# A change to a kernel

A Trainium2 kernel in raw Bass. Each change is traced through the code before it is run; then its result is given, and at the end why.

## The inputs

From the reference program:

~~~python
D_MODEL = 1024
BATCH = 1
SEQ = 512
DEPTH = 1
DEC_BATCH = 8
DEC_SEQ = 8
PAST_LEN = 1024
PAGE_SIZE = 128
N_META = 16
HEAD_DIM = 64
N_HEADS = D_MODEL // 128
N_KV = N_HEADS // 4
Q_PER_KV = N_HEADS // N_KV
WINDOW = 128
ATT_BLOCK = 128
GLA_HEADS = 4
GLA_DK = D_MODEL // 2
GLA_DV = D_MODEL
GLA_HK = GLA_DK // GLA_HEADS
GLA_HV = GLA_DV // GLA_HEADS
GLA_RANK = 16
GLA_TAU = 16.0
GLA_CHUNK = 64
N_GROUPS = 4
EXP_PER_GROUP = 8
N_EXPERTS = N_GROUPS * EXP_PER_GROUP
TOP_K = 2
D_EXPERT = D_MODEL // 4
DN_ALPHA = (2.0 * DEPTH) ** 0.25
DN_BETA = (8.0 * DEPTH) ** -0.25
EPS = 1e-5
IN_WIDTHS = (N_HEADS * HEAD_DIM, N_KV * HEAD_DIM, N_KV * HEAD_DIM, GLA_DK, GLA_DK, GLA_DV, GLA_RANK, GLA_DV, 2 * D_MODEL)
kernel_name = "hybrid_swa_gla_hmoe_decoder_step"
~~~

The reference program's inputs, by name, type and shape:

~~~text
x_prompt: float32 [1, 512, 1024]
x_sample: float32 [8, 8, 1024]
state_swa_k: float32 [1, 8, 128, 2, 64]
state_swa_v: float32 [1, 8, 128, 2, 64]
state_gla: float32 [1, 8, 4, 128, 256]
meta_tokens: float32 [16, 1024]
ln_emb_g: float32 [1024]
ln_emb_b: float32 [1024]
w_in: float32 [1, 1024, 5904]
b_gate: float32 [1, 2048]
attn_sink: float32 [1, 8]
w_alpha2: float32 [1, 16, 512]
b_alpha: float32 [1, 512]
gla_norm_g: float32 [1, 1024]
w_attn_br: float32 [1, 512, 1024]
w_gla_br: float32 [1, 1024, 1024]
w_out: float32 [1, 1024, 1024]
ln1_g: float32 [1, 1024]
ln1_b: float32 [1, 1024]
w_router_group: float32 [1, 1024, 4]
b_router_group: float32 [1, 4]
w_router_expert: float32 [1, 1024, 32]
b_router_expert: float32 [1, 32]
w_exp_gate: float32 [1, 32, 1024, 256]
w_exp_up: float32 [1, 32, 1024, 256]
w_exp_down: float32 [1, 32, 256, 1024]
ln2_g: float32 [1, 1024]
ln2_b: float32 [1, 1024]
~~~

## The kernel

This version passes the check below. Parts that the changes do not touch are left out, as marked.

~~~python
import concourse.bass as bass
from concourse import mybir
from contextlib import ExitStack
P = 128
D = 1024
KC = D // P
SEQ, NB_S, T_S, N_META = 512, 8, 8, 16
NS = NB_S * T_S
TQ = SEQ + NS
T = TQ + N_META
TILES = 5
ROWS = [P, P, P, P, NS]
ROWS_ALL = [P, P, P, P, NS + N_META]
HQ = TQ // 2
HA = T // 2
HEADS, N_KV, HD, WINDOW = 8, 2, 64, 128
GH, HK, HV = 4, 128, 256
CH = 64
NCH = SEQ // CH
RANK = 16
N_EXP, N_GRP, EPG, F = 32, 4, 8, 256
EPS = 1e-5
ALPHA = 2.0 ** 0.25
C_Q, C_K, C_V, C_GQ, C_GK, C_GV, C_GA, C_GR, C_GATE = 0, 512, 640, 768, 1280, 1792, 2816, 2832, 3856
MAX_PAIRS = 33
# ... lines 26 to 43 stand in the diff
VEC = {}
_at = 0
# ... lines 46 to 54 left out
def job_order():
# ... lines 56 to 84 left out
    for g in range(GH):
# ... lines 86 to 94 left out
        o += [(("sU", g, x), "V") for x in SU_ORDER]
    o += [(("gr", t, x), "A") for t in (3, 7) for x in range(2)]
    o += [(("yT", i, x), "V") for i in range(TILES) for x in range(2)]
# ... lines 98 to 106 stand in the diff
            o.append((("mix", 1, i), "V"))
        if i:
            o += [(("h1T", i - 1, 0), "A"), (("h1T", i - 1, 1), "V" if i == TILES else "A")]
    o.append((("rt", TILES - 1), "V"))
# ... lines 111 to 118 left out
def layout():
    at = {}
# ... lines 121 to 124 left out
        at[n] = top
        top += -(-w * 4 // 32) * 32
    at["end"] = top
    def inside(base, items):
        x = at[base]
        for n, w in items:
            at[n] = x
            x += -(-w * 4 // 32) * 32
        return x
# ... lines 134 to 151 left out
    at["wgu2"] = mid + 2 * GU + 2 * DN
    at["wd2"] = at["wgu2"] + GU
    assert at["wd2"] + DN <= at["yaT"]
    at["wgu3"], at["wd3"], at["wd4"] = at["ring"], at["ring"] + GU, at["ring"] + GU + DN
# ... lines 156 to 169 stand in the diff
    ALU, ACT, AX = mybir.AluOpType, mybir.ActivationFunctionType, mybir.AxisListType
# ... lines 171 to 174 left out
    for eng in "AV":
# ... lines 176 to 182 left out
    with ctx:
# ... lines 184 to 186 left out
        def sb(name, shape, dt=f32):
            n = 1
            for x in shape[1:]:
                n *= x
            views.append(name)
            ap = nc.alloc_sbuf_tensor_at(f"{name}_{len(views)}", [P, n], dt, offset=arena_base + AT[name])[:, :]
            if len(shape) == 3:
                ap = ap.rearrange("p (a b) -> p a b", b=shape[2])
            if len(shape) == 4:
                ap = ap.rearrange("p (a b c) -> p a b c", b=shape[2], c=shape[3])
            return ap
        def rounded(name, shape):
            return sb(name, shape, f32r)
        def sem(name):
            return ctx.enter_context(nc.semaphore(name))
        const = sb("const", [P, CONST_W])
        vec = sb("vec", [P, VEC_W])
        def cst(n):
            return const[:, CONST[n][0]:CONST[n][0] + CONST[n][1]]
# ... lines 206 to 208 left out
        bias = cst("bias").rearrange("p (h k c) -> p h k c", h=4, k=2)
        sbias = cst("sbias").rearrange("p (k c) -> p k c", k=2)
        lng, lnb = sb("lng", [P, D]), sb("lnb", [P, D])
        wrt = sb("wrt", [P, KC, 36])
        small = sb("small", [P, 256])
        ring = sb("ring", [P, RING + 2, SLOT])
        hx = sb("osb", [P, KC, T])
        ring_r = rounded("ring", [P, RING + 2, SLOT])
        hT_hi, hT_lo = rounded("hT", [P, KC, T]), rounded("osb", [P, KC, T])
        lo_r, lo_ln = rounded("hlo_r", [P, 5, T]), rounded("hlo_ln", [P, 3, T])
        gq, gk = sb("gq", [P, GH, TQ]), sb("gk", [P, GH, T])
        gq_flat = sb("gq", [P, GH * TQ])
        sg = sb("gq", [P, 8, TQ])
        gv = sb("gv", [P, TILES, D])
        yg_hi, yg_lo = rounded("gv", [P, 8, TQ]), rounded("gq", [P, 8, TQ])
        h, osb, mixT = sb("gv", [P, TILES, D]), sb("osb", [P, TILES, D]), sb("osb", [P, 8, TQ])
# ... lines 225 to 232 left out
        S, PT = sb("S", [P, 3, 512]), sb("PT", [P, 3, 4 * P])
        sbk, sbv, kbT = sb("sbk", [P, 8, P]), sb("sbv", [P, 8, P]), sb("kbT", [P, 8, P])
        stat = sb("stat", [P, 3, 16])
        kem, am = sb("kem", [P, 2, 5, P]), sb("am", [P, 2, 4 * P + NS])
        Sp, s0, kes = sb("Sp", [P, 9, 256]), sb("s0", [P, 8, 256]), sb("kes", [P, 8, P])
# ... lines 238 to 243 stand in the diff
        mv = small[:, 204:214].rearrange("p (i c) -> p i c", c=2)
        rstd = small[:, 214:224]
        epsc = small[:, 224:226]
        wgu = [[sb(f"wgu{2 * n + a}", [P, 2, KC, F]) for a in range(2)] for n in range(NSLOT)]
        wd = [[sb(f"wd{2 * n + a}", [P, 2, D]) for a in range(2)] for n in range(NSLOT)]
        Xg, XT, Yt = sb("Xg", [P, NX, D]), sb("XT", [P, KC, P]), sb("Yt", [P, NY, D])
        sil, act_, aT = sb("sil", [P, F]), sb("act", [P, F]), sb("aT", [P, 2, P])
        rowhot, onepair = sb("rowhot", [P, 10, P]), sb("onepair", [P, 10, 3, COLS])
# ... lines 252 to 258 stand in the diff
        wsel = ctx.enter_context(nc.sbuf_tensor("wsel", [P, 1], f32))
        rs_off = [0]
        rs_base = sb("rs", [P, 4 * TQ])
# ... lines 262 to 266 left out
        R = {}
# ... lines 268 to 273 left out
        psum = [ctx.enter_context(nc.psum_tensor(f"bank{n}", [P, 512], f32)) for n in range(NBANK)]
        last_bank = psum[NBANK - 1]
        def bank(key):
            return psum[INDEX[key] % NBANK]
        h_d = nc.dram_tensor("h_spill", [TILES * P, D], f32, kind="Internal").ap()
        h1_d = nc.dram_tensor("h1_rows", [TQ, D], f32, kind="Internal").ap()
        y_d = nc.dram_tensor("first_rows", [TQ, D], f32, kind="Internal").ap()
# ... lines 281 to 287 left out
        ln_in = sem("ln_in")
        wchunk = [sem(f"wchunk{n}") for n in range(RING)]
        psum_full = sem("psum_full")
        act_drained = sem("act_drained")
        dve_drained = sem("dve_drained")
# ... lines 293 to 307 left out
        yg_split = sem("yg_split")
# ... lines 309 to 314 stand in the diff
        dec_ready = sem("dec_ready")
        exp_ready = sem("exp_ready")
        qk_ready = sem("qk_ready")
# ... lines 318 to 323 stand in the diff
        s0_in = sem("s0_in")
# ... lines 325 to 333 left out
        h1_stored = sem("h1_stored")
# ... lines 335 to 347 left out
        gathered = [sem(f"gathered{n}") for n in range(NX)]
        y_sent = [sem(f"y_sent{n}") for n in range(NY)]
        idx_ready = sem("idx_ready")
        x_scaled, dn_half = sem("x_scaled"), sem("dn_half")
# ... lines 352 to 354 left out
        w_ready = sem("w_ready")
# ... lines 356 to 362 stand in the diff
        block = ctx.enter_context(nc.Block())
        def wait_job(eng, key):
            eng.wait_ge(act_drained if DRAINER[key] == "A" else dve_drained, DRAINS[key])
        def wait_inputs(eng):
            for i in range(TILES):
                eng.wait_ge(x_in[i], 32 if i == TILES - 1 else 16)
        def wait_full(eng, key):
            eng.wait_ge(psum_full, INDEX[key] + 1)
        def chunk_parts(n):
            slot = ring[:, PLACE[CHUNKS.index(n) % RING], :]
            w_in = A["w_in"][0].rearrange("(k p) n -> p k n", p=P)
            place = slot.rearrange("p (k n) -> p k n", n=256)
# ... lines 375 to 378 left out
            if n == "ga":
                place = slot[:, 0:KC * RANK].rearrange("p (k n) -> p k n", n=RANK)
                return place, [(place, w_in[:, :, C_GA:C_GA + RANK])]
            cols = {"kv": C_K, "gq": C_GQ, "gk": C_GK, "gv": C_GV, "gatesA": C_GATE, "gatesB": C_GATE + D}
# ... lines 383 to 394 left out
        def flat(n):
            w = KC * RANK if n == "ga" else 4 * 256 if n[:3] == "brA" else SLOT
            c, high = PLACE[CHUNKS.index(n) % RING], PLACE[RING + CHUNKS.index(n) % 2]
            return ring[:, c, 0:w], ring_r[:, c, 0:w], ring_r[:, high, 0:w]
        def parts(n):
            w = RANK if n == "ga" else 256
            _, low, high = flat(n)
# ... lines 402 to 420 stand in the diff
            eng.wait_ge(wchunk[c % RING], 16 * total)
        @block.sync
        def _(sp):
            def wo_half_in(x):
                w = A["w_out"][0].rearrange("(k p) n -> p k n", p=P)[:, :, 512 * x:512 * x + 512]
                for i in range(2):
                    sp.dma_start(wo_places[x][i].rearrange("p (k n) -> p k n", n=512), w[:, 4 * i:4 * i + 4, :])\
                      .then_inc(wo_in[x], 16)
            sp.dma_start(const[:, 0:384], A["const"][:, 0:384]).then_inc(const_in, 16)
            sp.dma_start(vec, A["vec"]).then_inc(const_in, 16)
            for c, n in enumerate(CHUNKS):
                if c == 0:
                    sp.wait_ge(x_in[2], 16)
                if c == 2:
                    wait_inputs(sp)
                if c >= RING:
                    wait_full(sp, LAST_USE[c - RING][1])
                for place, src in chunk_parts(n)[1]:
                    sp.dma_start(place, src).then_inc(wchunk[c % RING], 16)
                if n == "q1":
                    sp.dma_start(const[:, 384:CONST_W], A["const"][:, 384:CONST_W]).then_inc(tables_in, 16)
            wait_full(sp, ("gB", 7, 1))
            wo_half_in(0)
            wait_full(sp, ("bA", 7, 1))
            wo_half_in(1)
            def gate_up_in(e, n, a):
                for half, w in enumerate(("w_exp_gate", "w_exp_up")):
                    sp.dma_start(wgu[n][a][:, half], A[w][0][e, :, :].rearrange("e (p k) f -> p (e k) f", p=P))\
                      .then_inc(wg_in[n], 16)
            def down_in(e, n, a):
                sp.dma_start(wd[n][a][:, :, :], A["w_exp_down"][0][e, :, :].rearrange("e (p k) n -> p (e k) n", p=P))\
                  .then_inc(wd_in[n], 16)
            def expert(g, a):
# ... lines 454 to 471 stand in the diff
                n, k = use(g, NSLOT)
                sp.wait_ge(gu_full[n], k)
                for a in range(2):
                    gate_up_in(experts[a], n, a)
            def pair_down_in(g, experts):
                n, k = use(g, NSLOT)
                sp.wait_ge(dn_full[n], k)
# ... lines 479 to 485 left out
            sp.wait_ge(list_ready, 1)
            pairs = sp.value_load(lst[0:1, 128:129], min_val=FIXED + 1, max_val=MAX_PAIRS)
            with sp.Fori(FIXED, pairs) as g:
                both = [bass.ds(sp.value_load(lst[0:1, bass.ds(g * 2 + a, 1)], min_val=0, max_val=N_EXP - 1), 1)
# ... lines 490 to 495 stand in the diff
            pool.dma_start(w2[:, :], A["w_alpha2"][0]).then_inc(w2_in, 16)
            pool.dma_start(lng, A["ln_emb_g"].partition_broadcast(P)).then_inc(ln_in, 16)
            pool.dma_start(lnb, A["ln_emb_b"].partition_broadcast(P)).then_inc(ln_in, 16)
            for i in range(TILES):
                cols = slice(i * P, i * P + ROWS_ALL[i])
# ... lines 501 to 505 left out
            for b in range(2):
                k, vv = (("state_swa_k", 5), ("state_swa_v", 6))[b]
                s_in = A[k][0]
                pool.dma_start(O[vv][0][:, 0:WINDOW - T_S], s_in[:, T_S:WINDOW]).then_inc(out_done, 16)
                OUTS[0] += 1
            pool.dma_start(y_d[0:SEQ, :], A["x_prompt"][0]).then_inc(y_set, 16)
            pool.dma_start(y_d[SEQ:TQ, :], A["x_sample"].rearrange("b t d -> (b t) d")).then_inc(y_set, 16)
# ... lines 513 to 551 left out
            pool.dma_start(lng, A["ln2_g"][0].partition_broadcast(P)).then_inc(ln_in, 16)
            pool.dma_start(lnb, A["ln2_b"][0].partition_broadcast(P)).then_inc(ln_in, 16)
            pool.wait_ge(h1_stored, 16 * TILES)
            pool.wait_ge(y_set, 32)
            pool.wait_ge(tb_ready, 1)
            def hold(g):
                if not isinstance(g, int):
                    pool.sem_inc(pool_held, 1)
            def gather(g, rows):
                n, _ = x_place(g)
                pool.indirect_dma_start(out=Xg[:, n, :], out_offset=None, in_=h1_d[:, :],
                                        in_offset=bass.IndirectOffsetOnAxis(ap=rows, axis=0),
                                        bounds_check=TQ - 1, oob_is_err=False).then_inc(gathered[n], 16)
            def send(g, rows):
# ... lines 566 to 568 left out
                pool.indirect_dma_start(out=y_d[:, :], out_offset=bass.IndirectOffsetOnAxis(ap=rows, axis=0),
                                        in_=Yt[:, n, :], in_offset=None,
                                        bounds_check=TQ - 1, oob_is_err=False).then_inc(y_sent[n], 16)
            def previous(g, rows):
# ... lines 573 to 593 stand in the diff
            for g in range(FIXED):
                send(g, tbi[:, 1, g:g + 1])
                if g + NX <= FIXED:
# ... lines 597 to 624 stand in the diff
        @block.scalar
        def _(act):
            chain = [0]
            def link(ins):
                chain[0] += 1
                ins.then_inc(act_chain, 1)
                act.wait_ge(act_chain, chain[0])
# ... lines 632 to 644 left out
            def sums(i):
# ... lines 646 to 649 left out
                link(act.activation(gq_flat[0:r, 0:D], h[0:r, i, :], ACT.Square, bias=mv[0:r, i, 0:1],
                                    accum_out=mv[0:r, i, 1:2]))
# ... lines 652 to 665 left out
            def turned(i):
                r = ROWS_ALL[i]
                cols = slice(i * P, i * P + r)
# ... lines 669 to 746 left out
            for u in range(n + 2):
                if u < n:
# ... lines 749 to 757 left out
                    else:
                        pv = S[:, u % 3, 0:136]
# ... lines 760 to 792 left out
            for g in range(GH):
# ... lines 794 to 807 left out
                for i in range(5):
# ... lines 809 to 812 left out
                    ins = act.activation(junk[0:r, :], osb[0:r, i, g * HV:g * HV + HV], ACT.Square,
                                         accum_out=ss[0:r, 4 * i + g:4 * i + g + 1])
# ... lines 815 to 821 left out
            for i in range(TILES):
                cols = slice(i * P, i * P + ROWS[i])
                wait_job(act, ("yT", i, 1))
                act.activation(yg_hi[:, :, cols], sg[:, :, cols], ACT.Copy).then_inc(yg_high, 1)
            act.wait_ge(sp_out, 16 * GH)
            act.wait_ge(s0_out, 16 * GH)
            act.activation(ya_hi, yaT, ACT.Copy).then_inc(ya_high, 1)
            for y in range(4):
                if y:
                    high(f"gatesB{y}")
                for name, dst, o in (("gA", sgA, 0), ("gB", sgB, 8)):
                    for n in range(4):
                        m, x = 2 * y + n // 2, n % 2
                        if y:
                            wait_job(act, ("bB", m - 2, x))
                        drain((name, m, x), dst[:, n, :], bank((name, m, x))[:, 0:HQ], func=ACT.Sigmoid,
                              bias=vc("bgate")[:, o + m:o + m + 1])
# ... lines 839 to 844 stand in the diff
                    for x in range(2 if i < TILES else 0):
# ... lines 846 to 859 left out
            def drain_xt(g):
# ... lines 861 to 864 left out
                act.activation(xv, xv, ACT.Copy, scale=ALPHA / 2).then_inc(x_scaled, 1)
# ... lines 866 to 871 left out
            def drain_at(g):
                act.wait_ge(at_full, g + 1)
                act.activation(aT, psum[4][:, 0:F].rearrange("p (k c) -> p k c", k=2), ACT.Copy).then_inc(at_done, 1)
            def step(ins, g, n):
                ins.then_inc(z_step, 1)
                act.wait_ge(z_step, 5 * g - 5 + n)
            def squares(g):
# ... lines 879 to 885 stand in the diff
                step(act.activation(epsc[:, 1:2], epsc[:, 0:1], ACT.Silu), g, 5)
# ... lines 887 to 889 left out
            for g in range(FIXED):
                if g + 1 < FIXED:
                    silu(g + 1)
# ... lines 893 to 900 stand in the diff
                silu(g)
                drain_at(g)
                squares(g)
                drain_xt(g + 1)
        @block.vector
        def _(dve):
            chain = [0]
            def link(ins):
                chain[0] += 1
                ins.then_inc(dve_chain, 1)
                dve.wait_ge(dve_chain, chain[0])
            def half_statistics(buf, i, r, x):
                link(dve.bn_stats(bst[0:r, i, 6 * x:6 * x + 6], buf[0:r, i, 512 * x:512 * x + 512]))
# ... lines 914 to 946 left out
            def turned(i):
                r = ROWS_ALL[i]
                wait_full(dve, ("hT", i, 1))
                cols = slice(i * P, i * P + r)
                for k in range(4):
                    ins = dve.tensor_scalar(hx[:, 4 + k, cols], bank(("hT", i, 1))[:, k * P:k * P + r],
                                            vc("embg")[:, 4 + k:5 + k], vc("embb")[:, 4 + k:5 + k], ALU.mult, ALU.add)
# ... lines 954 to 1017 left out
                        dve.scalar_tensor_tensor(c, bank(key)[:, 0:w], HK ** -0.5 if n == "gq" else 1.0, c, ALU.mult,
                                                 ALU.mult).then_inc(dve_drained, 1)
# ... lines 1020 to 1164 left out
            for i in range(TILES):
                r = ROWS[i]
                for x in range(2):
# ... lines 1168 to 1170 left out
                    dve.tensor_tensor(sv, bank(key)[:, :].rearrange("p (k c) -> p k c", k=4)[:, :, 0:r], sv, ALU.mult)\
                       .then_inc(dve_drained, 1)
            for i in range(TILES):
                cols = slice(i * P, i * P + ROWS[i])
                dve.wait_ge(yg_high, i + 1)
# ... lines 1176 to 1181 stand in the diff
                for n in range(4):
                    key = ("bA", 2 * y + n // 2, n % 2)
                    wait_full(dve, key)
                    wait_job(dve, ("gA", 2 * y + n // 2, n % 2))
# ... lines 1186 to 1191 stand in the diff
                    wait_full(dve, key)
                    wait_job(dve, ("gB", m, x))
                    wait_job(dve, ("bA", m, x))
                    link(dve.tensor_tensor(sgB[:, n, :], bank(key)[:, 0:HQ], sgB[:, n, :], ALU.mult))
                    dve.tensor_tensor(mixT[:, m, x * HQ:x * HQ + HQ], sgA[:, n, :], sgB[:, n, :], ALU.add)\
# ... lines 1197 to 1202 stand in the diff
            link(dve.memset(R["lg"], 0.0))
            dve.wait_ge(h_back, 16 * TILES)
            dve.wait_ge(ln_in, 64)
            def logits(i):
                r = ROWS[i]
                key = ("rt", i)
# ... lines 1209 to 1226 stand in the diff
                else:
                    normalise(1, h1, i, r).then_inc(h1_normal, 1)
                    logits(3)
# ... lines 1230 to 1234 left out
                    ins.then_inc(dve_drained, 1)
                link(dve.tensor_tensor(h1[0:r, i, :], h1[0:r, i, :], lng[0:r, :], ALU.mult))
                dve.tensor_tensor(h1[0:r, i, :], h1[0:r, i, :], lnb[0:r, :], ALU.add).then_inc(h1_ready, 1)
            logits(4)
            wait_job(dve, ("rt", 4))
# ... lines 1240 to 1282 left out
            dve.tensor_scalar(R["cnt"], bank(key)[:, 0:32], 1.0, 0.5, ALU.max, ALU.subtract).then_inc(dve_drained, 1)
# ... lines 1284 to 1292 left out
            link(dve.scalar_tensor_tensor(v3("V", 32), pos, 63.5, R["nt"].rearrange("p (i e) -> p i e", i=1)
                                          .broadcast_to([P, TILES, 32]), ALU.is_gt, ALU.mult))
            dve.tensor_tensor(v3("V", 32), v3("V", 32), pos, ALU.add).then_inc(dve_drained, 1)
# ... lines 1296 to 1300 left out
            link(dve.tensor_scalar(R["pair"], R["slot"], 63.5, 1.0 / P, ALU.subtract, ALU.mult))
            link(dve.tensor_scalar(R["pair"], R["pair"], ROUND, ROUND, ALU.add, ALU.subtract))
            link(dve.scalar_tensor_tensor(R["p10"], R["pair"], -float(P), R["slot"], ALU.mult, ALU.add))
# ... lines 1304 to 1310 stand in the diff
            pair_values(0).then_inc(hot_ready, 1)
# ... lines 1312 to 1314 left out
            link(ins)
# ... lines 1316 to 1322 stand in the diff
            link(dve.tensor_reduce(R["gsum"], v3("eg", 4), AX.X, ALU.add))
# ... lines 1324 to 1330 left out
            dve.tensor_scalar(R["eg1"], R["eg1"], cst("plow"), float(N_EXP - 1), ALU.add, ALU.min).then_inc(ids_ready, 1)
# ... lines 1332 to 1335 left out
            rows, second, prompt = (R["t320"][:, a * COLS:b * COLS] for a, b in ((0, 2), (2, 3), (3, 4)))
            link(dve.tensor_copy(rows, bank(key)[:, 0:2 * COLS]))
            dve.wait_ge(tb_ready, 1)
            dve.sem_inc(dve_drained, 1)
            link(dve.scalar_tensor_tensor(second, rows[:, 0:COLS], float(PAD_ROW), rows[:, COLS:2 * COLS], ALU.add, ALU.subtract))
            dve.tensor_copy(tbi[:, 2, :], second)
            link(dve.tensor_scalar(prompt, second, float(SEQ), float(2 * PAD_ROW), ALU.is_lt, ALU.mult))
            dve.scalar_tensor_tensor(tbi[:, 3, :], second, -float(SEQ), prompt, ALU.add, ALU.add).then_inc(finish_ready, 1)
            link(dve.tensor_scalar(lst[0:1, 128:129], R["inc"][0:1, 31:32], float(FIXED + 1), None, ALU.add))
# ... lines 1345 to 1351 stand in the diff
            def drain_xt(g):
                dve.wait_ge(xt_full, g + 1)
                dve.tensor_copy(XT[:, 4:8, :], psum[1][:, :].rearrange("p (k c) -> p k c", k=4)).then_inc(xt_dve, 1)
# ... lines 1355 to 1359 left out
            def scaled(g, weight):
# ... lines 1361 to 1365 left out
                dve.scalar_tensor_tensor(yv[:, 0:512], psum[5][:, :], weight, xv[:, 0:512], ALU.mult, ALU.add)
# ... lines 1367 to 1383 stand in the diff
                dve.wait_ge(u_done, g)
                dve.scalar_tensor_tensor(Ut, Ut, z_stat[:, 6:7], lnb, ALU.mult, ALU.add).then_inc(z_ready, 1)
# ... lines 1386 to 1388 left out
            dve.wait_ge(ln_in, 96)
            for g in range(FIXED):
                if g + 1 < FIXED:
# ... lines 1392 to 1400 stand in the diff
                dve.tensor_copy(wsel[:, 0:1], tbw[:, bass.ds(g, 1)]).then_inc(w_ready, 1)
# ... lines 1402 to 1408 stand in the diff
            def open_bank(key):
# ... lines 1410 to 1416 left out
            def split_product(out, stat, mov, first, last):
                (sh, sl), (mh, ml) = stat, mov
                pe.matmul(out, sh, mh, start=first, stop=False)
                pe.matmul(out, sh, ml, start=False, stop=False)
                return pe.matmul(out, sl, mh, start=False, stop=last)
# ... lines 1422 to 1662 left out
            for y in range(4):
# ... lines 1664 to 1668 left out
                for n, (high, low), nk in (("A", (ya_hi, ya_lo), 4), ("B", (yg_hi, yg_lo), 8)):
# ... lines 1670 to 1675 left out
                    for m, x, cols in blocks:
                        bk = open_bank(("b" + n, m, x))
                        t = slice(x * HQ, x * HQ + HQ)
                        for kc in range(nk):
                            ins = split_product(bk[:, 0:HQ], (wh[:, kc, cols], wl[:, kc, cols]),
                                                (high[:, kc, t], low[:, kc, t]), kc == 0, kc == nk - 1)
                        full(ins)
            wait_job(pe, ("bB", 7, 1))
            pe.wait_ge(wrt_in, 16 * 2)
# ... lines 1685 to 1695 stand in the diff
                wait_job(pe, ("h1T", i, 1))
                bk = open_bank(("rt", i))
                r = ROWS[i]
                for kc in range(KC):
# ... lines 1700 to 1708 stand in the diff
                    mix_job(1, i)
# ... lines 1710 to 1794 left out
            pairs = pe.value_load(lst[0:1, 128:129], min_val=FIXED + 1, max_val=MAX_PAIRS)
# ... lines 1796 to 1800 left out
def constants():
    import numpy as np
    c = np.zeros((P, CONST_W), np.float32)
    def put(n, a):
        o, w = CONST[n]
        c[:, o:o + w] = np.asarray(a, np.float32).reshape(a.shape[0], -1) if a.shape[0] == P else a
# ... lines 1807 to 1814 left out
    put("scan", np.tile(scan, (P, 1)))
# ... lines 1816 to 1833 left out
    put("i4", np.tile(np.arange(4) - 99.0, (P, 1)))
    put("i8", np.tile(np.arange(8) - 99.0, (P, 1)))
    tok = p[:, None] + P * np.arange(TILES)[None, :]
    put("i4v", np.where((tok < TQ)[:, :, None], np.arange(4) - 99.0, 0.0).reshape(P, 20))
# ... lines 1838 to 1844 stand in the diff
    put("eid", np.tile(first, (P, 1)))
    put("e31", np.tile(P * 16 - 64 - first, (P, 1)))
# ... lines 1847 to 1852 left out
def kernel(**inputs):
# ... lines 1854 to 1862 left out
    def put(n, a):
        v[:, VEC[n][0]:VEC[n][0] + VEC[n][1]] = a
    sink = _np.asarray(inputs["attn_sink"])[0]
    put("sink", _np.broadcast_to(sink, (P, HEADS)))
    put("ssink", _np.tile(_np.repeat(sink.reshape(2, 4), T_S, axis=1), (1, 4)).T)
# ... lines 1868 to 1880 left out
    O = [nc.dram_tensor(f"out_{i}", shape, _mybir.dt.float32, kind="ExternalOutput").ap()
# ... lines 1882 to 1885 left out
~~~

## The check

Each version is built for the chip and then run in the instruction-level simulator with its race detector on. The run must end, and the outputs must be finite and agree with the reference within bounds. A version can fail by a data race, a semaphore race, a deadlock, NaN or inf, wrong values, a read of memory that it has not written, or a refusal by the build. The simulator fills memory that was never written with NaN and refuses most reads of bytes that still belong to an earlier tile.

## Change 1, to the kernel above

~~~diff
--- before.py
+++ after.py
@@ -26,18 +26,19 @@
 FIXED = 15
 NSLOT = 3
 COLS = MAX_PAIRS + 1
-NX, NY = 4, 1
+NX, NY, NP = 3, 1, 2
 ROUND = 12582912.0
 PAD_ROW = 4096
 NBANK = 8
 RING = 4
 SLOT = KC * 256
 PLACE = [0, 1, 2, 4, 3, 5]
+OUT_PLACE = [0, 1, 2, 3]
 CONST = {}
 _at = 0
 for _n, _w in (("ident", 128), ("tri", 128), ("ones", 128), ("scan", T), ("bias", 2048), ("sbias", 272),
                ("cmask", 64), ("smask", 64), ("bmask", 8), ("i4", 4), ("i8", 8), ("i4v", 20), ("inval", 10), ("restart", 160), ("vals", 10), ("pid", 1), ("plow", 1), ("eid", 32), ("e31", 32),
-               ("iota", 128)):
+               ("iota", COLS), ("place", 128)):
     CONST[_n] = (_at, _w)
     _at += _w
 CONST_W = _at
@@ -98,9 +99,10 @@
     for y in range(4):
         for n, eng in (("gA", "A"), ("gB", "A"), ("bA", "V"), ("bB", "V")):
             o += [((n, m, x), eng) for m in (2 * y, 2 * y + 1) for x in range(2)]
+    o.append((("mix", 0, 0), "V"))
     for i in range(TILES + 1):
-        if i < TILES:
-            o.append((("mix", 0, i), "V"))
+        if i + 1 < TILES:
+            o.append((("mix", 0, i + 1), "V"))
         if i >= 2:
             o.append((("rt", i - 2), "V"))
         if i < TILES:
@@ -156,14 +158,14 @@
     assert at["wd4"] + DN <= mid
     at["wgu4"], at["onepair"] = at["osb"], at["osb"] + GU
     assert at["onepair"] + 4 * 10 * 3 * COLS <= at["R"]
-    inside("h1", [("Xg", NX * D), ("Yt", NY * D)])
+    inside("h1", [("Xg", NX * D), ("Yt", NY * D), ("Pv1", D)])
     at["wgu5"], at["wd5"] = at["h1T"], at["h1T"] + GU
     assert at["wd5"] + DN <= top
     inside("yaT", [("sil", F), ("act", F), ("aT", F), ("Ut", D)])
     at["XT"] = at["rowhot"] = at["const"] + 4 * CONST["bias"][0]
     assert at["XT"] % 32 == 0 and at["rowhot"] + 4 * 10 * P <= at["const"] + 4 * CONST["cmask"][0]
-    at["Pv"] = at["XT"] + 4 * KC * P
-    assert at["Pv"] + 4 * D <= at["const"] + 4 * CONST["sbias"][0]
+    at["Pv0"] = at["XT"] + 4 * KC * P
+    assert at["Pv0"] + 4 * D <= at["const"] + 4 * CONST["sbias"][0]
     return at
 def decoder_kernel(nc, A, O):
     f32, i32 = mybir.dt.float32, mybir.dt.int32
@@ -238,6 +240,8 @@
         qz, junk = sb("qz", [P, 576]), sb("junk", [P, 256])
         sgA, sgB = sb("sgA", [P, 4, HQ]), sb("sgB", [P, 4, HQ])
         h1 = sb("h1", [P, TILES, D])
+        mix_hi, mix_lo = rounded("gv", [P, 8, TQ]), rounded("osb", [P, 8, TQ])
+        wo_hi = [rounded(n, [P, 2, SLOT]) for n in ("hT", "gq")]
         fin, em = small[:, 0:68].rearrange("p (g c) -> p g c", c=17), small[:, 68:104].rearrange("p (g c) -> p g c", c=9)
         ss, rr = small[:, 104:124], small[:, 124:144]
         bst = small[:, 144:144 + 60].rearrange("p (i c) -> p i c", c=12)
@@ -252,7 +256,7 @@
         tbi = ctx.enter_context(nc.sbuf_tensor("tbi", [P, 4, COLS], i32))
         tbw = ctx.enter_context(nc.sbuf_tensor("tbw", [P, COLS], f32))
         w2 = ctx.enter_context(nc.sbuf_tensor("w2", [RANK, GH * HK], f32))
-        Pv, Ut = sb("Pv", [P, D]), sb("Ut", [P, D])
+        Pv, Ut = [sb(f"Pv{n}", [P, D]) for n in range(NP)], sb("Ut", [P, D])
         z_stat = small[:, 204:212]
         lst = ctx.enter_context(nc.sbuf_tensor("lst", [1, 132], i32))
         idx = ctx.enter_context(nc.sbuf_tensor("idx", [P, 4, 2], i32))
@@ -309,6 +313,7 @@
         ya_high = sem("ya_high")
         ya_split = sem("ya_split")
         wo_in = [sem("wo_in0"), sem("wo_in1")]
+        wo_high, wo_split, mix_high, mix_split = sem("wo_high"), sem("wo_split"), sem("mix_high"), sem("mix_split")
         spilled = sem("spilled")
         h_back = sem("h_back")
         log_ready = sem("log_ready")
@@ -318,6 +323,7 @@
         state_in = sem("state_in")
         rows_moved = sem("rows_moved")
         y_set = sem("y_set")
+        all_stored = sem("all_stored")
         max_ready = sem("max_ready")
         p_exp = sem("p_exp")
         p_norm = sem("p_norm")
@@ -356,7 +362,7 @@
         y_rows = sem("y_rows")
         out_done = sem("out_done")
         finish_ready = sem("finish_ready")
-        prev_in = sem("prev_in")
+        prev_in = [sem(f"prev_in{n}") for n in range(NP)]
         z_sum, z_step, z_sq, z_ready, u_done = sem("z_sum"), sem("z_step"), sem("z_sq"), sem("z_ready"), sem("u_done")
         z_added, z_rstd, rows_out = sem("z_added"), sem("z_rstd"), sem("rows_out")
         OUTS = [0]
@@ -402,19 +408,25 @@
             return [ap.rearrange("p (k n) -> p k n", n=w) for ap in (high, low)]
         def wait_split(eng, n):
             eng.wait_ge(w_split, CHUNKS.index(n) + 1)
-        wo_places = [[ring[:, PLACE[0], :], ring[:, PLACE[1], :]], [ring[:, PLACE[2], :], ring[:, PLACE[RING], :]]]
+        wo_places = [[ring[:, OUT_PLACE[2 * x + i], :] for i in range(2)] for x in range(2)]
         def use(g, n):
             return (g % n, g // n) if isinstance(g, int) else (FIXED % n, g + (FIXED // n - FIXED))
         def x_place(g):
             return (g % NX, g // NX) if isinstance(g, int) else (FIXED % NX, g + (FIXED // NX - FIXED))
         def y_place(g):
             return (g % NY, g // NY) if isinstance(g, int) else (FIXED % NY, g + (FIXED // NY - FIXED))
+        def prev_place(g):
+            return (g % NP, (g + 1) // NP) if isinstance(g, int) else (FIXED % NP, g + ((FIXED + 1) // NP - FIXED))
+        def wait_previous(eng, g):
+            n, k = prev_place(g)
+            eng.wait_ge(prev_in[n], k * 16)
         def wait_y_free(eng, g):
             n, k = y_place(g)
             if not isinstance(g, int) or k:
                 eng.wait_ge(y_sent[n], k * 16)
-        def wo(x, kc):
-            return wo_places[x][kc // 4][:, kc % 4 * 512:kc % 4 * 512 + 512]
+        def wo_parts(x, kc):
+            at, i, c = OUT_PLACE[2 * x + kc // 4], kc // 4, slice(kc % 4 * 512, kc % 4 * 512 + 512)
+            return wo_hi[x][:, i, c], ring_r[:, at, c]
         def wait_chunk(eng, n):
             c = CHUNKS.index(n)
             total = sum(len(chunk_parts(m)[1]) for k, m in enumerate(CHUNKS[:c + 1]) if k % RING == c % RING)
@@ -454,18 +466,20 @@
                 return slice(g + 16 * a, g + 16 * a + 1)
             wait_full(sp, ("bB", 7, 1))
             sp.wait_ge(h_back, 16 * TILES)
-            for a in range(2):
-                gate_up_in(expert(0, a), 0, a)
+            gate_up_in(expert(0, 0), 0, 0)
+            wait_full(sp, ("mix", 0, TILES - 1))
+            gate_up_in(expert(0, 1), 0, 1)
+            wait_full(sp, ("mix", 1, TILES - 1))
             for a in range(2):
                 down_in(expert(0, a), 0, a)
-            gate_up_in(expert(1, 0), 1, 0)
-            down_in(expert(1, 0), 1, 0)
-            wait_full(sp, ("mix", 1, TILES - 1))
-            gate_up_in(expert(1, 1), 1, 1)
-            down_in(expert(1, 1), 1, 1)
+            for a in range(2):
+                gate_up_in(expert(1, a), 1, a)
+            for a in range(2):
+                down_in(expert(1, a), 1, a)
+            wait_full(sp, ("rt", TILES - 1))
+            sp.wait_ge(gathered[0], 16)
             gate_up_in(expert(2, 0), 2, 0)
             down_in(expert(2, 0), 2, 0)
-            wait_full(sp, ("rt", TILES - 1))
             gate_up_in(expert(2, 1), 2, 1)
             down_in(expert(2, 1), 2, 1)
             def pair_gate_up_in(g, experts):
@@ -490,6 +504,8 @@
                         for a in range(2)]
                 pair_gate_up_in(g, both)
                 pair_down_in(g, both)
+            sp.wait_ge(rows_out, pairs * 32)
+            sp.sem_inc(all_stored, 1)
         @block.gpsimd
         def _(pool):
             wait_inputs(pool)
@@ -573,21 +589,19 @@
                 n, k = y_place(g - 1) if isinstance(g, int) else (FIXED % NY, g + (FIXED // NY - FIXED - 1))
                 pool.wait_ge(y_sent[n], k * 16 + 16)
                 hold(g)
-                if not isinstance(g, int) or g > 1:
-                    pool.wait_ge(z_sq, g - 1)
+                n, k = prev_place(g)
+                pool.indirect_dma_start(out=Pv[n], out_offset=None, in_=y_d[:, :],
+                                        in_offset=bass.IndirectOffsetOnAxis(ap=rows, axis=0),
+                                        bounds_check=TQ - 1, oob_is_err=False).then_inc(prev_in[n], 16)
+            def finish(g, prompt, sample):
+                if not isinstance(g, int) or g:
+                    pool.wait_ge(z_ready, g)
                     hold(g)
-                    pool.wait_ge(u_done, g - 1)
-                    hold(g)
-                pool.indirect_dma_start(out=Pv, out_offset=None, in_=y_d[:, :],
-                                        in_offset=bass.IndirectOffsetOnAxis(ap=rows, axis=0),
-                                        bounds_check=TQ - 1, oob_is_err=False).then_inc(prev_in, 16)
-            def finish(g, prompt, sample):
-                pool.wait_ge(z_ready, g)
-                hold(g)
-                pool.indirect_dma_start(out=O[0][0], out_offset=bass.IndirectOffsetOnAxis(ap=prompt, axis=0), in_=Ut,
+                rows = Yt[:, 0, :] if isinstance(g, int) and g == 0 else Ut
+                pool.indirect_dma_start(out=O[0][0], out_offset=bass.IndirectOffsetOnAxis(ap=prompt, axis=0), in_=rows,
                                         in_offset=None, bounds_check=SEQ - 1, oob_is_err=False).then_inc(rows_out, 16)
                 pool.indirect_dma_start(out=O[1].rearrange("b t d -> (b t) d"),
-                                        out_offset=bass.IndirectOffsetOnAxis(ap=sample, axis=0), in_=Ut,
+                                        out_offset=bass.IndirectOffsetOnAxis(ap=sample, axis=0), in_=rows,
                                         in_offset=None, bounds_check=NS - 1, oob_is_err=False).then_inc(rows_out, 16)
             for g in range(NX):
                 gather(g, tbi[:, 0, g:g + 1])
@@ -597,28 +611,27 @@
                     gather(g + NX, tbi[:, 0, g + NX:g + NX + 1])
                 if g == 0:
                     pool.wait_ge(finish_ready, 1)
+                if g:
+                    finish(g - 1, tbi[:, 2, g - 1:g], tbi[:, 3, g - 1:g])
                 previous(g + 1, tbi[:, 2, g + 1:g + 2])
-                if g:
-                    finish(g, tbi[:, 2, g:g + 1], tbi[:, 3, g:g + 1])
+            finish(FIXED - 1, tbi[:, 2, FIXED - 1:FIXED], tbi[:, 3, FIXED - 1:FIXED])
             pairs = pool.value_load(lst[0:1, 128:129], min_val=FIXED + 1, max_val=MAX_PAIRS)
             with pool.Fori(FIXED, pairs) as g:
                 n, k = x_place(g)
                 pool.wait_ge(gathered[n], k * 16 + 16)
                 wait_y_free(pool, g)
                 hold(g)
-                pool.wait_ge(prev_in, g * 16)
+                wait_previous(pool, g)
                 hold(g)
-                pool.wait_ge(rows_out, g * 32 - 32)
+                pool.wait_ge(rows_out, g * 32)
                 hold(g)
                 pool.tensor_copy(idx[:, :, :], tbi[:, :, bass.ds(g, 2)]).then_inc(idx_ready, 1)
                 pool.wait_ge(idx_ready, g + (1 - FIXED))
                 hold(g)
                 send(g, idx[:, 1, 0:1])
                 gather(g + 1, idx[:, 0, 1:2])
+                finish(g, idx[:, 2, 0:1], idx[:, 3, 0:1])
                 previous(g + 1, idx[:, 2, 1:2])
-                finish(g, idx[:, 2, 0:1], idx[:, 3, 0:1])
-                pool.wait_ge(rows_out, g * 32)
-                hold(g)
             pool.wait_ge(out_done, 16 * OUTS[0])
             pool.wait_ge(sp_out, 16 * GH)
             pool.wait_ge(s0_out, 16 * GH)
@@ -839,6 +852,24 @@
                     high(f"br{name[1]}{y}")
                 if y < 3:
                     high(f"gatesA{y + 1}")
+            def out_high(x):
+                act.wait_ge(wo_in[x], 32)
+                for i in range(2):
+                    act.activation(wo_hi[x][:, i, :], wo_places[x][i], ACT.Copy).then_inc(wo_high, 1)
+            def mixed_high(i):
+                cols = slice(i * P, i * P + ROWS[i])
+                act.activation(mix_hi[:, :, cols], mixT[:, :, cols], ACT.Copy).then_inc(mix_high, 1)
+            wait_full(act, ("gB", 7, 1))
+            out_high(0)
+            wait_full(act, ("bB", 7, 0))
+            wait_job(act, ("bB", 7, 0))
+            mixed_high(0)
+            mixed_high(1)
+            wait_full(act, ("bB", 7, 1))
+            out_high(1)
+            wait_job(act, ("bB", 7, 1))
+            for i in range(2, TILES):
+                mixed_high(i)
             for i in range(TILES + 1):
                 if i:
                     r = ROWS[i - 1]
@@ -879,7 +910,7 @@
                 step(act.activation(epsc[:, 1:2], epsc[:, 0:1], ACT.Sqrt), g, 1)
                 act.wait_ge(z_sum, g)
                 for x in range(2):
-                    step(act.activation(last_bank[:, :], Pv[:, 512 * x:512 * x + 512], ACT.Square, bias=z_stat[:, 0:1],
+                    step(act.activation(last_bank[:, :], Pv[prev_place(g)[0]][:, 512 * x:512 * x + 512], ACT.Square, bias=z_stat[:, 0:1],
                                         accum_out=z_stat[:, 1 + x:2 + x]), g, 2 + x)
                 step(act.activation(z_stat[:, 4:5], z_stat[:, 1:2], ACT.Identity, scale=1.0 / D, bias=epsc[:, 0:1]), g, 4)
                 act.activation(z_stat[:, 5:6], z_stat[:, 2:3], ACT.Sqrt, scale=1.0 / D, bias=z_stat[:, 4:5]).then_inc(z_sq, 1)
@@ -893,8 +924,9 @@
                 drain_at(g)
                 if g + 2 <= FIXED:
                     drain_xt(g + 2)
-                if g:
-                    squares(g)
+                if g > 1:
+                    squares(g - 1)
+            squares(FIXED - 1)
             act.wait_ge(list_ready, 1)
             pairs = act.value_load(lst[0:1, 128:129], min_val=FIXED + 1, max_val=MAX_PAIRS)
             with act.Fori(FIXED, pairs) as g:
@@ -1176,6 +1208,11 @@
                 dve.tensor_tensor(yg_lo[:, :, cols], sg[:, :, cols], yg_hi[:, :, cols], ALU.subtract).then_inc(yg_split, 1)
             dve.wait_ge(ya_high, 1)
             dve.tensor_tensor(ya_lo, yaT, ya_hi, ALU.subtract).then_inc(ya_split, 1)
+            def out_low(x):
+                for i in range(2):
+                    dve.wait_ge(wo_high, 2 * x + i + 1)
+                    dve.tensor_tensor(ring_r[:, OUT_PLACE[2 * x + i], :], wo_places[x][i], wo_hi[x][:, i, :], ALU.subtract)\
+                       .then_inc(wo_split, 1)
             for y in range(4):
                 low(f"brA{y}")
                 low(f"brB{y}")
@@ -1186,6 +1223,8 @@
                     dve.tensor_tensor(sgA[:, n, :], bank(key)[:, 0:HQ], sgA[:, n, :], ALU.mult).then_inc(dve_drained, 1)
                 if y < 3:
                     low(f"gatesA{y + 1}")
+                else:
+                    out_low(0)
                 for n in range(4):
                     m, x = 2 * y + n // 2, n % 2
                     key = ("bB", m, x)
@@ -1197,6 +1236,15 @@
                        .then_inc(dve_drained, 1)
                 if y < 3:
                     low(f"gatesB{y + 1}")
+            def mixed_low(i):
+                cols = slice(i * P, i * P + ROWS[i])
+                dve.wait_ge(mix_high, i + 1)
+                dve.tensor_tensor(mix_lo[:, :, cols], mixT[:, :, cols], mix_hi[:, :, cols], ALU.subtract).then_inc(mix_split, 1)
+            mixed_low(0)
+            mixed_low(1)
+            out_low(1)
+            for i in range(2, TILES):
+                mixed_low(i)
             lg = R["lg"].rearrange("p (i b) -> p i b", b=36)
             wait_full(dve, ("mix", 0, 0))
             dve.tensor_copy(R["val"][:, 0:10], cst("vals"))
@@ -1209,18 +1257,23 @@
                 wait_full(dve, key)
                 dve.tensor_tensor(lg[0:r, i, :], bank(key)[0:r, 0:36], vc("brout")[0:r, :], ALU.add)\
                    .then_inc(dve_drained, 1)
+            def half_row(x, i):
+                r = ROWS[i]
+                key = ("mix", x, i)
+                wait_full(dve, key)
+                hv = h1[0:r, i, 512 * x:512 * x + 512]
+                dve.scalar_tensor_tensor(hv, hv, ALPHA, bank(key)[0:r, :], ALU.mult, ALU.add)\
+                   .then_inc(dve_drained, 1)
+                wait_job(dve, key)
+                half_statistics(h1, i, r, x)
+            half_row(0, 0)
             for i in range(TILES):
                 r = ROWS[i]
-                for x in range(2):
-                    key = ("mix", x, i)
-                    wait_full(dve, key)
-                    hv = h1[0:r, i, 512 * x:512 * x + 512]
-                    dve.scalar_tensor_tensor(hv, hv, ALPHA, bank(key)[0:r, :], ALU.mult, ALU.add)\
-                       .then_inc(dve_drained, 1)
-                    if x == 0 and i >= 2:
-                        logits(i - 2)
-                    wait_job(dve, key)
-                    half_statistics(h1, i, r, x)
+                if i + 1 < TILES:
+                    half_row(0, i + 1)
+                if i >= 2:
+                    logits(i - 2)
+                half_row(1, i)
                 statistics(i, r)
                 if i < TILES - 1:
                     link(normalise(1, h1, i, r))
@@ -1304,7 +1357,7 @@
             def ten(ap, n):
                 return ap.rearrange("p (c n) -> p c n", n=1).broadcast_to([P, ap.shape[1], n])
             hot = R["hot"].rearrange("p (c n) -> p c n", n=COLS)
-            link(dve.tensor_tensor(hot, cst("iota")[:, 0:COLS].rearrange("p (c n) -> p c n", c=1)
+            link(dve.tensor_tensor(hot, cst("iota").rearrange("p (c n) -> p c n", c=1)
                                    .broadcast_to([P, 10, COLS]), ten(R["pair"], COLS), ALU.is_equal))
             def pair_values(n):
                 return dve.tensor_tensor(onepair[:, :, n, :], hot, ten(R["val"][:, 10 * n:10 * n + 10], COLS), ALU.mult)
@@ -1316,7 +1369,7 @@
             link(dve.tensor_tensor(R["val"][:, 10:20], R["val"][:, 0:10], R["e10"], ALU.mult))
             pair_values(1).then_inc(hot_ready, 1)
             for n in range(2):
-                dve.tensor_tensor(rowhot[:, 5 * n:5 * n + 5, :], cst("iota").rearrange("p (c n) -> p c n", c=1)
+                dve.tensor_tensor(rowhot[:, 5 * n:5 * n + 5, :], cst("place").rearrange("p (c n) -> p c n", c=1)
                                   .broadcast_to([P, 5, P]), ten(R["p10"][:, 5 * n:5 * n + 5], P), ALU.is_equal)\
                    .then_inc(hot_ready, 1)
             dve.wait_ge(rt_exp, 1)
@@ -1345,7 +1398,9 @@
             key = ("tbw",)
             wait_full(dve, key)
             dve.tensor_copy(tbw[:, :], last_bank[:, 0:COLS])
-            dve.memset(Pv, 0.0)
+            dve.wait_ge(h1_stored, 16 * TILES)
+            for n in range(NP):
+                dve.memset(Pv[n], 0.0)
             dve.tensor_copy(lst[0:1, 0:128], last_bank[0:1, P:2 * P]).then_inc(dve_drained, 1)
             wait_job(dve, key)
             dve.sem_inc(list_ready, 1)
@@ -1367,17 +1422,18 @@
                 dve.wait_ge(dn_full[n], k + 1)
                 dve.scalar_tensor_tensor(yv[:, 512:D], psum[6][:, :], weight, xv[:, 512:D], ALU.mult, ALU.add)\
                    .then_inc(y_rows, 1)
-            def finished(g):
-                dve.wait_ge(prev_in, g * 16)
+            def added(g):
+                pv = Pv[prev_place(g)[0]]
+                wait_previous(dve, g)
                 dve.wait_ge(y_rows, g + 1)
-                dve.scalar_tensor_tensor(Pv, Pv, 1.0, Yt[:, y_place(g)[0], :], ALU.mult, ALU.add,
-                                         accum_out=z_stat[:, 3:4]).then_inc(z_added, 1)
+                dve.scalar_tensor_tensor(pv, pv, 1.0, Yt[:, y_place(g)[0], :], ALU.mult, ALU.add, accum_out=z_stat[:, 3:4])\
+                   .then_inc(z_added, 1)
                 dve.wait_ge(z_added, g)
                 dve.tensor_scalar(z_stat[:, 0:1], z_stat[:, 3:4], -1.0 / D, None, ALU.mult).then_inc(z_sum, 1)
-                if not isinstance(g, int) or g > 1:
-                    dve.wait_ge(rows_out, g * 32 - 32)
+            def normal(g):
+                dve.wait_ge(rows_out, g * 32)
                 dve.wait_ge(z_sum, g)
-                dve.scalar_tensor_tensor(Ut, Pv, z_stat[:, 0:1], lng, ALU.add, ALU.mult).then_inc(u_done, 1)
+                dve.scalar_tensor_tensor(Ut, Pv[prev_place(g)[0]], z_stat[:, 0:1], lng, ALU.add, ALU.mult).then_inc(u_done, 1)
                 dve.wait_ge(z_sq, g)
                 dve.reciprocal(z_stat[:, 6:7], z_stat[:, 5:6]).then_inc(z_rstd, 1)
                 dve.wait_ge(z_rstd, g)
@@ -1392,9 +1448,13 @@
                     gate(g + 1)
                 if g + 2 <= FIXED:
                     drain_xt(g + 2)
+                if g > 1:
+                    added(g - 1)
                 scaled(g, tbw[:, g:g + 1])
-                if g:
-                    finished(g)
+                if g > 1:
+                    normal(g - 1)
+            added(FIXED - 1)
+            normal(FIXED - 1)
             pairs = dve.value_load(lst[0:1, 128:129], min_val=FIXED + 1, max_val=MAX_PAIRS)
             with dve.Fori(FIXED, pairs) as g:
                 dve.wait_ge(y_rows, g)
@@ -1402,7 +1462,8 @@
                 gate(g)
                 dve.wait_ge(w_ready, g + (1 - FIXED))
                 scaled(g, wsel[:, 0:1])
-                finished(g)
+                added(g)
+                normal(g)
                 drain_xt(g + 1)
         @block.tensor
         def _(pe):
@@ -1685,11 +1746,13 @@
             def mix_job(x, i):
                 bk = open_bank(("mix", x, i))
                 r = ROWS[i]
+                cols = slice(i * P, i * P + r)
+                pe.wait_ge(mix_split, i + 1)
                 if i == 0:
-                    pe.wait_ge(wo_in[x], 32)
+                    pe.wait_ge(wo_split, 2 * x + 2)
                 for kc in range(KC):
-                    ins = pe.matmul(bk[0:r, :], mixT[:, kc, i * P:i * P + r], wo(x, kc), start=(kc == 0),
-                                    stop=(kc == KC - 1))
+                    ins = split_product(bk[0:r, :], (mix_hi[:, kc, cols], mix_lo[:, kc, cols]), wo_parts(x, kc), kc == 0,
+                                        kc == KC - 1)
                 full(ins)
             def router_job(i):
                 wait_job(pe, ("h1T", i, 0))
@@ -1700,9 +1763,10 @@
                     ins = pe.matmul(bk[0:r, 0:36], h1T[:, kc, i * P:i * P + r], wrt[:, kc, :], start=(kc == 0),
                                     stop=(kc == KC - 1))
                 full(ins)
+            mix_job(0, 0)
             for i in range(TILES + 1):
-                if i < TILES:
-                    mix_job(0, i)
+                if i + 1 < TILES:
+                    mix_job(0, i + 1)
                 if i >= 2:
                     router_job(i - 2)
                 if i < TILES:
@@ -1838,7 +1902,12 @@
     put("inval", np.tile((tok >= TQ) * 64.0 * 200, (1, 2)))
     put("restart", np.tile(np.arange(5 * N_EXP) % 5 != 0, (P, 1)) * 1.0)
     put("vals", np.concatenate([tok, tok], axis=1) - float(PAD_ROW))
-    put("iota", np.tile(np.arange(P), (P, 1)))
+    put("iota", np.tile(np.arange(COLS), (P, 1)))
+    at = np.arange(64)
+    row = 32 * (at // 32) + 4 * (at % 8) + at // 8 % 4
+    place = np.zeros(P)
+    place[row], place[64 + row] = at, 64 + at
+    put("place", np.tile(place, (P, 1)))
     put("pid", np.where(p < N_EXP, -1, (p - N_EXP) // 2)[:, None])
     put("plow", np.where(p < N_EXP, p // 2 + 16 * (p % 2), 0)[:, None])
     first = P * (np.arange(N_EXP) % 16) + 64 * (np.arange(N_EXP) // 16)
~~~

### Trace

1. Hunks in order.
- Constants: `NX, NY, NP = 3, 1, 2`, `OUT_PLACE`, `iota` cut to COLS=34, new `place` of 128.
- `job_order`: mix(0,·) runs one tile ahead.
- Layout: `Pv1` after Yt inside h1, `Pv0` in the bias space.
- Views: `mix_hi` on gv, `mix_lo` on osb, `wo_hi` on hT and gq.
- Semaphores: `wo_high`, `wo_split`, `mix_high`, `mix_split`, `all_stored`, and `prev_in` as two.
- Helpers: `prev_place`, `wait_previous`, `wo_parts`.
- SP: expert loads regated, end wait on `rows_out`.
- Pool: `previous` without its waits, `finish` now from pair 0, reordered.
- ACT: `out_high`, `mixed_high`, squares one pair late.
- DVE: `out_low`, `mixed_low`, `half_row`, `added`/`normal`, memset of both Pv.
- PE: split product in `mix_job`, new order.
- Constant data: `iota`, `place`.

2. Do the sizes fit? Inside h1: 3D + 1D + 1D = 5D, exactly the five tiles. The bias space holds 2048 floats: XT 1024 + Pv0 1024 = 2048. `rowhot` uses 1280 floats and overlaps Pv0's first 256, but the memset of Pv0 follows `wait_full(dve, ("tbw",))`, as did the old one. The XT offset is (384+600)*4 = 3936 = 32*123. The const table grows by 34 floats, which is small.

3. Is `place` a permutation? For at in 0..31, row = 4*(at%8) + at//8 covers 0..31 once; at 32..63 adds 32, and the second half adds 64. Since `p10` is in 0..127 and each half stays in its half, experts keep their rows. `iota` with 34 values covers every pair index.

4. Output weights. `OUT_PLACE` gives slots 0,1 and 2,3; the old lists gave PLACE[0]=0, PLACE[1]=1, PLACE[2]=2, PLACE[4]=3, so the slots are the same. `wo_hi[0]` takes 2*2048*4 = 16384 B of hT (8*592*4 = 18944 B). It is written after `wait_full(act, ("gB", 7, 1))`, the last gate job reading hT. `wo_hi[1]` on gq replaces `yg_lo` only after bB(7,1) is full. Both hold.

5. `mixed_high(0)` and `(1)` write gv columns 0..255 after bB(7,0). Is bB(7,1) still reading `yg_hi`? Yes, but at columns 288..575, disjoint. Columns 256 up are written after bB(7,1). The mixT columns below 288 are complete by `wait_job(act, ("bB", 7, 0))`. `mix_lo` overwrites mixT element for element, after ACT's read, by `mix_high`.

6. Cycle among these? DVE `out_low(0)` waits `wo_high` 1, 2; ACT needs wo_in[0] = 32; SP needs gB(7,1). DVE then drains bB, ACT passes, DVE does mixed_low 0, 1, and `out_low(1)` needs wo_high 3, 4 after bB(7,1). PE needs wo_split 2 and mix_split 1 for mix(0,0), then wo_split 4 for mix(1,0). No arrow returns. The PE, DVE and list orders agree: mix(0,0); then mix(0,i+1), rt(i-2), mix(1,i). At i=4 DVE drains mix(1,4) after rt(2), then rt(3).

7. SP loads. wgu1 waits mix(0,4), and wd0, wd1 and the second slot wait mix(1,4). wgu3, wd3, wd4 cover 16384+8192+8192 = 32768 B of ring, slots 0..3, after mix(1,4). The address of `mid` and the h1T base are in left-out lines, so wgu0's overlap cannot be formed. `gathered[0]` >= 16 is met by gather(0) alone, since gather(3) follows send(0).

8. Pv slots. g=1: slot 1, count 1; g=2: slot 0, count 1; g=3: slot 1, count 2; g=15: slot 1, count 8. Dynamic count is g-7, giving 8 at 15 and 9 at 16. Gathers into slot 0 of Xg for 0,3,...,15 make 6, or 96 = 5*16+16. Pool iteration g writes Pv[(g+1)%2], last read by pair g-1. `finish(g-1)` before it waits `z_ready` g-1, which follows `u_done` and `z_sq`. For g=1 there is no such wait, but Pv0 has only the memset, ordered by the y_rows that send waits on. Pv1's memset over h1 tile 4 is covered by `dve.wait_ge(h1_stored, 16 * TILES)`.

9. Counts of `rows_out`: finishes 0..g-1 give 32g, waited in `normal(g)`. At Pool g=15, 480 means finishes 0..14. SP's end `pairs * 32` matches. z_step stays 5 per pair. Pool finish(g-1) needs normal(g-1), which runs after scaled(g); scaled(g) needs from Pool only what is issued before finish(g-1), such as send(g-1) and gather(g+2). No cycle there.

10. `added(g-1)` reads Yt before `scaled(g)` overwrites it on the same in-order engine, with `z_added` waited before scaled. z_stat columns are reread only after `z_sq`. This part closes.

11. What does `finish(0)` read? `rows = Yt[:, 0, :] if isinstance(g, int) and g == 0 else Ut`, issued twice in Pool iteration 1, after send(1) and gather(4), with no later wait before `previous(2)`. NY=1, so Yt has one slot. Who overwrites it next? DVE iteration 2 runs added(1), then scaled(2), then normal(1).

12. Which wait holds scaled(2) back from those two reads? The Yt release is `wait_y_free`, g=2: n=0, k=2, y_sent >= 32, met by send(0) and send(1). The finish(0) DMAs increment `rows_out`, not `y_sent`. The first DVE wait on them is in `normal(1)`, `dve.wait_ge(rows_out, g * 32)` = 32, after scaled(2). added(1) waits prev_in[1] >= 16, from previous(1), issued earlier. drain_xt(4) depends on gather(4), also earlier than finish(0). The Trainium skill page on DMA says two DMAs through one engine are not ordered in completion; only the full semaphore count tells. So y_sent = 32 says nothing about finish(0). The opening lines of `scaled` are left out, but they are unchanged code from a version in which no Yt read used `rows_out`.

13. Could the reads be empty? Pair 0 has no earlier pair, so its `second` rows are probably padding beyond the bounds, and no output row depends on the bytes. A detector that counts only moved rows would see nothing; one that takes the source operand would see 128 partitions of Yt read against a DVE write. Choosing Yt over the never-written Ut suggests that the source counts as read.

14. Forecast: values, slots and counts hold. The riskiest access is finish(0) reading Yt, unordered against scaled(2). If the detector counts the source, a data race is reported; a pass remains possible if padded rows are not counted.

Verdict before the run: it fails with a data race (chance of passing: 42 in 100).

### Result

The version failed with a data race.

~~~text
RaceCondition: Single-core race (core 0)
WRITE(Yt_73_121) without proper synchronization with prior op READ(Yt_73_121) that updates rows_out to 32, but this WRITE only waited on rows_out >= 0. The prior op is SDMA packets on SWDGE queue 0 (qPoolDynamic) engines 0,1,2,3,4,5,6,7,8,9,10,11,12,13,14,15 (#64 on engine 0).
Prior Instruction I-543 :  PL DMACopy out=[dt.float32@out_1_set:[[1024, 64], [1, 1024]]] in=[dt.float32@Yt_73_121_set:[[1024, 128], [1, 1024]], dt.int32@tbi_set+102:[[136, 128], [1, 1]], R[Pool_val_63_541]] queue=qPoolDynamic mode=Copy oob_is_err=False cce_op=AluOpType.bypass single_packet=False ant_dge_precooked=False  update:S[rows_out]+=16
Current Instruction I-3371 : DVE TensorScalarPtr wait:S[dn_half]>=3 out=[dt.float32@Yt_73_121_set:[[1024, 128], [1, 512]]] in=[dt.float32@bank5_set:[[512, 128], [1, 512]], dt.float32@tbw_set+2:[[34, 128], [1, 1]], dt.float32@Xg_71_119_set+2048:[[3072, 128], [1, 512]]] op0=AluOpType.mult reverse0=False op1=AluOpType.add reverse1=False apply_transpose=False is_tensor_scalar_addr=False is_scalar_tensor_tensor=True is_tensor_tensor_scan=False negate_second_output=False 
~~~

## Trying a fix

Steps 11 and 12 found this. I-543, the sample DMA of finish(0), reads Yt and brings rows_out to 32. I-3371 is the first half of scaled(2) and waits only dn_half >= 3. The repair tried makes DVE wait for rows_out 32 before that overwrite.

~~~diff
--- before.py
+++ after.py
@@ -1451,4 +1451,6 @@
                 if g > 1:
                     added(g - 1)
+                if g == 2:
+                    dve.wait_ge(rows_out, 32)
                 scaled(g, tbw[:, g:g + 1])
                 if g > 1:
~~~

The full 32 covers both finish(0) reads, and DVE order carries it to every later Yt write. Pool issues finish(0) without anything from scaled(2), so no cycle appears. finish(1) needs z_ready from normal(1), after the new wait, so its increments cannot race. Later Ut reads already have the wait in normal. The remaining risk is a second fault behind this one, in the dynamic loop or in left-out send and expert-load lines. Chance of passing: 77 in 100.

The patched version passed the check.

The run confirms that holding `scaled(2)` until `rows_out` reaches 32 removes the reported race and that no second fault stood behind it; no chip ran the patched version. The patch cures the fault. It gives up the overlap of `scaled(2)` with the two `finish(0)` DMAs and makes the same wait in `normal(1)` redundant. It keeps the rest of the change, and the printed lines show no other place to mend.

## Why change 1 failed

The deciding rule is from the Trainium skill's page on DMA: a DMA is known to be done when its own full semaphore count has arrived. The count of a DMA issued before it, as `y_sent` = 32 from `send(1)` is here, says nothing about it. The detector applies this to the source read as well.

Before the change, `finish` began with pair 1 and read only Ut, whose next write waited on `rows_out`. No output DMA but `send` read Yt, so `y_sent` sufficed.

On a chip the overlap is real, but it likely harms nothing: the patched version still sends unnormalised rows from this call and its values agree. Pair 0's rows are probably padding, dropped by `bounds_check`.

The trace in hindsight. Steps 11 and 12 decided it: they named the writer, the reader and the late wait. Step 2 is false in "(384+600)*4 = 3936 = 32*123": T is 512+64+16 = 592, so the offset is (384+592)*4 = 3904 = 32*122; the alignment still holds. Step 1's "`previous` without its waits" goes too far: the waits on `z_sq` and `u_done` are gone, but its wait on `y_sent` stays. Step 10's "reread only after `z_sq`" holds for the rewriting of the columns, not for every read: `normal` reads `z_stat[:, 0:1]` after `z_sum` alone. Step 8's "Pool iteration g writes Pv[(g+1)%2], last read by pair g-1" is true only in the unrolled loop: in `pool.Fori`, `prev_place` gives slot FIXED % NP = 1 every time, last read by pair g, and the `finish(g, ...)` issued before `previous(g + 1, ...)` waits for `z_ready` g, so that reuse is ordered too. The result settles step 13's open doubt: the detector counts the source operand, 128 partitions of 1024 floats. That pair 0's rows are padding stays a guess, made likely by the values of the patched version. Step 7's open overlap for wgu0 rested on left-out lines; the same loads stand in the patched version, which passed. Step 12 also leaned on the left-out opening of `scaled`, and the message's `rows_out >= 0` bears it out.

To carry over. When an output DMA is given a different source buffer, check that the next write of that buffer is ordered after that DMA's read, for instance by a wait on its semaphore in the writer itself or through a chain of waits that leads to the writer; the existing release count (here `y_sent`) may cover only the old readers. Do this even for a transfer whose rows may all be dropped, since this detector counts the source read.
